# A change to a kernel

A Trainium2 kernel in raw Bass. Each change is traced through the code before it is run; then its result is given, and at the end why.

## The inputs

From the reference program:

~~~python
D_MODEL = 1024
BATCH = 1
SEQ = 512
DEPTH = 1
GRID_W = 64
CTX_LEN = 256
NA_HEADS = 8
NA_HEAD_DIM = 64
NA_WIDTH = NA_HEADS * NA_HEAD_DIM
NA_KH = 8
NA_KW = 16
NA_QB_W = 16
NA_KB_W = NA_QB_W + NA_KW
NA_NCB = GRID_W // NA_QB_W
HG_HEADS = 4
HG_DK = 128
HG_WIDTH = HG_HEADS * HG_DK
HG_CHUNK = 64
MIX_WIDTH = NA_WIDTH + HG_WIDTH
IN_COLS = 3 * NA_WIDTH + 5 * HG_WIDTH
PEER_HEADS = 8
PEER_NKEYS = 128
PEER_EXPERTS = PEER_NKEYS * PEER_NKEYS
PEER_TOPK = 16
PEER_DQ = 256
PEER_BLOCK = 128
N_MOD = 6
EPS = 1e-6
DEPTH_2 = 2
BLOCK = 128
RET_HEADS = 4
RET_DIM = 128
SB_HEADS = 8
SB_DIM = 64
DIFF_HEADS = 8
DIFF_DIM = 64
REL_BUCKETS = 32
REL_MAX_DIST = 128
D_FF = 2816
CONV_W = 3
ALPHA = (2 * DEPTH_2) ** 0.25
BETA = (8 * DEPTH_2) ** -0.25
LN_EPS = 1e-5
ROPE_BASE = 10000.0
RET_W = RET_HEADS * RET_DIM
SB_W = SB_HEADS * SB_DIM
EVEN_IN = 4 * RET_W + 3 * SB_W
EVEN_SPLITS = [RET_W, 2 * RET_W, 3 * RET_W, 4 * RET_W, 4 * RET_W + SB_W, 4 * RET_W + 2 * SB_W]
def setup_inputs(seed=0):
    out = dict(first_inputs(seed))
    for name, value in second_inputs(seed + 1).items():
        if name != "x":
            out[name + "_2"] = value
    return out
def setup_inputs(seed=0):
    import zlib
    import numpy as np
    out = dict(_drawn_inputs(seed))
    spreads = {}
    factors = {'b_mod': 4.555,
     'norm1': 4.495,
     'norm2': 13.128,
     'na_rpb': 8.0,
     'hg_lb': 4.556,
     'hg_norm': 5.717,
     'lam_q1_2': 8.0,
     'lam_k1_2': 8.0,
     'lam_q2_2': 42.44,
     'lam_k2_2': 33.528,
     'subln_g_2': 27.516,
     'conv_b_2': 6.339}
    for name, (base, spread) in spreads.items():
        noise = np.random.default_rng([zlib.crc32(name.encode()), seed]).standard_normal(out[name].shape)
        drawn = base * np.exp(spread * noise) if base else spread * noise
        out[name] = jnp.asarray(drawn.astype(out[name].dtype))
    for name, factor in factors.items():
        out[name] = (out[name] * factor).astype(out[name].dtype)
    return out
~~~

## The kernel

This version passes the check below. Parts that the changes do not touch are left out, as marked.

~~~python
from contextlib import ExitStack
import concourse.bass as bass
import numpy as np
from concourse import mybir
F32 = mybir.dt.float32
F32R = mybir.dt.float32r
U32 = mybir.dt.uint32
U8 = mybir.dt.uint8
ALU = mybir.AluOpType
ACT = mybir.ActivationFunctionType
AX = mybir.AxisListType
P = 128
D = 1024
KT = D // P
S = 512
C = 256
# ... lines 17 to 22 left out
HG_HEADS, HG_UNIT = 4, 128
# ... lines 24 to 28 left out
FT = D_FF // P
# ... lines 30 to 34 left out
LN_MIN = 2.0 ** -63
LN_EXP, SILU = "natural_log_exp_and_others", "silu_and_others"
# ... lines 37 to 66 left out
NORM_FROM = {name: KT * j for j, name in enumerate(("h1", "hc", "h2", "x2", "x3", "x4", "x5", "out"))}
PARAMS = [("norm1", KT), ("norm2", KT), ("norm_f", KT), ("b_mod", 48), ("hg_lb", 16), ("hg_norm", HG_HEADS),
# ... lines 69 to 75 left out
def build(nc, t):
    ctx = ExitStack()
    place = {}
    with ctx:
# ... lines 80 to 92 left out
        XL, XC = sb("XL", [P, KT, S]), sb("XC", [P, KT, C])
        HL, HC = sb("HL", [P, KT, S]), sb("HC", [P, KT, C])
# ... lines 95 to 105 left out
        PS = ctx.enter_context(nc.psum_tensor("PS", [P, 8 * 512], F32))
        PEER_UV = nc.dram_tensor("peer_uv", (NKEYS * NKEYS, 2 * D), F32, kind="Internal").ap()
        def bank(b, a=0, n=512):
            return PS[:, b * 512 + a:b * 512 + a + n]
        def ar(a, n):
            return AR[:, a:a + n]
        def par(name):
            a, n = PCOL[name]
            return PAR[:, a:a + n]
# ... lines 115 to 128 left out
        class Steps:
            def __init__(self, eng, s):
                self.eng, self.s, self.n = eng, s, 0
            def done(self, ins):
                ins.then_inc(self.s, 1)
                self.n += 1
            def wait(self):
                self.eng.wait_ge(self.s, self.n)
# ... lines 137 to 150 left out
        Z = [ar(12288, 3072), ar(15360, 3072)]
# ... lines 152 to 156 left out
        EW = ar(27648, 3072)
# ... lines 158 to 171 left out
        def rotary(eng, steps, src, dst, tmp):
            x1, x2 = (src.rearrange("p (n x) s -> p x n s", x=2)[:, x] for x in range(2))
            y1, y2 = (dst.rearrange("p (n x) s -> p x n s", x=2)[:, x] for x in range(2))
            cos, sin = (c.unsqueeze(1).to_broadcast([P, 2, S]) for c in (COS, SIN))
            ta, tb = (tmp[:, 1024 * j:1024 * j + 1024].rearrange("p (n s) -> p n s", n=2) for j in range(2))
            for y, c1, c2, op in ((y1, cos, sin, ALU.subtract), (y2, sin, cos, ALU.add)):
                eng.tensor_tensor(ta, x1, c1, ALU.mult)
                steps.done(eng.tensor_tensor(tb, x2, c2, ALU.mult))
                steps.wait()
                steps.done(eng.tensor_tensor(y, ta, tb, op))
                steps.wait()
# ... lines 183 to 188 left out
        BT = EW.rearrange("p (h k m) -> p h k m", h=NA_HEADS, k=NA_KH)
        HM = HLF[:, 3072:3584].bitcast(U8)
        MROWS = [ar(8192, 512), EW[:, 2048:2560], STAT[:]]
# ... lines 192 to 198 left out
        NA_STEPS = NA_HEADS // 2 * NCB
        HALVES = [slice(0, 64), slice(64, P)]
        NEGMAX, ROWSUM, ROWINV = (SMALL[:, 32 * j:32 * j + 32] for j in range(3))
        B = HLF[:, 0:3072]
# ... lines 203 to 208 stand in the diff
        Q2 = ar(6144, 2048).rearrange("p (a b) -> p a b", a=4)
        SCALL = ar(16384, 2048 * TT).rearrange("p (t a b) -> p t a b", t=TT, a=16)
        SC = [SCALL[:, j] for j in range(TT)]
        SC2 = ar(24576, 2048).rearrange("p (a b) -> p a b", a=16)
# ... lines 213 to 234 left out
        RO = EW[:, 0:2048].rearrange("p (a b) -> p a b", a=4)
        RSQ = HLF[:, 0:2048].rearrange("p (a b) -> p a b", a=4)
        RST = HLF[:, 2048:4096].rearrange("p (a b) -> p a b", a=4)
        SBL, SBP = [HLF[:, 0:SBW], EW[:, 0:SBW]], [HLF[:, SBW:2 * SBW], EW[:, SBW:2 * SBW]]
# ... lines 239 to 264 left out
        n1 = {"use": 0, **{k: sem(f"n1_{k}") for k in ("sq", "sum", "root", "scaled")}}
        rms_sems = {k: sem(f"rms_{k}") for k in ("res", "sq", "sum", "root", "scaled")}
        n2, nf = ({"use": j, **rms_sems} for j in range(2))
        ln_sems = {k: sem(f"ln_{k}") for k in ("res", "sq", "sum", "root", "scaled", "mean", "dev")}
        ln = [{"use": j, **ln_sems} for j in range(4)]
        def after(eng, s, key, n, per):
            eng.wait_ge(s[key], s["use"] * per + n)
        v_turned, eye_ready = sem("v_turned"), sem("eye_ready")
        proj = [sem(f"proj{j}_evacuated") for j in range(3)]
        na = {k: sem(f"na_{k}") for k in ("bias", "s", "max", "exp", "p", "t", "pt", "av", "o", "inv")}
        lb_ready = sem("lower_bound_ready")
        hg_sems = {k: sem(f"hg_{k}") for k in ("f", "lf", "ready", "qe", "at", "d", "e", "qk", "a", "p", "kd", "kt",
                                               "kz", "u")}
        hg = [{"use": d, **hg_sems} for d in range(2)]
# ... lines 279 to 292 left out
        up = [{"use": l, **up_sems} for l in range(2)]
# ... lines 294 to 296 left out
        def copy_rows(eng, i, done):
            rows, x = slice(COPY_ROWS * (i // 2), COPY_ROWS * (i // 2 + 1)), i % 2
# ... lines 299 to 301 left out
        def _(sp):
            sp.dma_start(XL[:], t["xl"]).then_inc(s_in, 16)
            sp.dma_start(PAR[:], t["par"]).then_inc(s_in, 16)
# ... lines 305 to 321 left out
        def _(pool):
# ... lines 323 to 329 left out
            for i in range(2 * NA_STEPS):
# ... lines 331 to 337 left out
                pool.tensor_tensor(NBM[i % 4].rearrange("p (k j) -> p k j", k=NA_KH), BT[:, h, :, QB - off:QB - off + KB],
                                   par("na_mask")[:, KB * b:KB * b + KB].unsqueeze(1).to_broadcast([P, NA_KH, KB]),
                                   ALU.add).then_inc(na["bias"], 1)
# ... lines 341 to 344 left out
            for d in range(2):
                s = hg[d]
                pool.memset(AT[d], 0.0).then_inc(s["at"], 1)
                after(pool, s, "ready", 1, 1)
                for y in range(14):
                    m, half = 1 << (y // 2), y % 2
                    if y >= 2:
                        after(pool, s, "qk", y - 1, 14)
                    bv = B[:, 1024 * half:1024 * half + 1024].rearrange("p (n m) -> p n m", m=2 * m)
                    ev = EW[:, 1024 * half:1024 * half + 1024].rearrange("p (n m) -> p n m", m=2 * m)
                    lo, hi = slice(0, m), slice(m, 2 * m)
                    n = 512 // m
                    qs, ks, ref = (hi, lo, bv[:, :, m - 1:m]) if d == 0 else (lo, hi, bv[:, :, m:m + 1])
# ... lines 358 to 368 stand in the diff
            pool.dma_start(KEYS, t["keys"]).then_inc(s_keys, 16)
            barrier(pool, 7)
            pool.wait_ge(uv_copied, 16 * (COPIES - NA_STEPS))
            pool.wait_ge(uv_copied_late, 16 * NA_STEPS)
            pool.wait_ge(chunk_used, FIRST["wq"] + 16)
            pool.wait_ge(pk_s, 16)
            for i, (tt, lo, hi) in enumerate(PARTS):
# ... lines 376 to 387 left out
            pool.wait_ge(proj[1], 8)
# ... lines 389 to 407 left out
        def _(pe):
# ... lines 409 to 412 left out
            def tile(xs, k, cols=slice(None)):
                return [x[:, k, cols] for x in xs]
            def tiles(c, n, xs, name, to, free, base=0, xs2=None, to2=None, follow=None, lead=None):
# ... lines 416 to 428 left out
                for i in range(together, n):
                    pe.wait_ge(w_split, nth_split(c + i) + 1)
                    b = base + i
                    if b >= 3:
                        if isinstance(free, dict):
                            after(pe, free, "res", b - 2, KT)
# ... lines 435 to 448 left out
            def token_tiles(c, stationary, first, free, base):
                if free is not None:
                    pe.wait_ge(free, base)
                for j in range(4):
                    pe.wait_ge(w_split, nth_split(c + j) + 1)
                    for i, (xs, cols) in enumerate(stationary):
# ... lines 455 to 460 left out
            def token_columns(n):
                return slice(P * n, P * n + P)
# ... lines 463 to 469 left out
            def add_up(b, x, k, s, ready, total):
                after(pe, s, ready, k + 1, KT)
# ... lines 472 to 492 left out
            main, side = (lambda i: bank(i % 3)), (lambda i: bank(3 + i % 3, 0, C))
            eyes = IDN_R[:].unsqueeze(1).to_broadcast([P, 4, P])
            def keep_clock(b, n):
                for _ in range(n):
                    pe.matmul(bank(b), IDN_R[:], eyes, start=True, stop=True)
# ... lines 498 to 501 left out
            total(1, SQ[:, 4096:6144].rearrange("p (k s) -> p k s", k=KT), None, C).then_inc(ctx_sum, 1)
# ... lines 503 to 508 left out
            keep_clock(5, 16)
            free = proj[0]
# ... lines 511 to 530 left out
            keep_clock(7, 8)
            barrier(pe, 2)
            def na_scores(t):
# ... lines 534 to 537 left out
                for x, r in enumerate(HALVES):
                    pe.matmul(bank(2 * (t % 2) + x, 256, 256), QT[r, pair, P * b:P * b + P], KC[r, pair, :],
                              start=True, stop=True)
                for x, r in enumerate(HALVES):
# ... lines 542 to 554 left out
            def na_values(t):
# ... lines 556 to 559 left out
                for j, w in enumerate((2 * b, 2 * b + 1, 8, 9)):
                    for x, r in enumerate(HALVES):
# ... lines 562 to 565 left out
            keep_clock(7, 6)
# ... lines 567 to 579 left out
            for d in range(2):
                s = hg[d]
                modulate(6)
                after(pe, s, "ready", 1, 1)
                for x in range(16):
                    half = x % 2
                    if x >= 2:
                        after(pe, s, "p", x - 1, 16)
                        after(pe, s, "qk", x - 1, 14)
                    for u in range(8):
                        a = (8 * half + u) * P
                        lhs, rhs = (Z[d], HQ) if x < 2 else (QK, QK)
                        mm = pe.matmul(PS[:, a:a + P], lhs[:, a:a + P], rhs[:, a:a + P], start=True, stop=True)
# ... lines 593 to 602 stand in the diff
                    mm.then_inc(s["kt"], 1)
                after(pe, s, "kz", 6, 6)
                for j in range(5):
                    for h in range(HG_HEADS):
                        u, n = unit(d, j, h)
                        mm = pe.matmul(bank(j, P * h, P), Z[d][:, u * P:u * P + P], IV[:, n, P * h:P * h + P],
# ... lines 609 to 611 left out
            for h in range(HG_HEADS):
# ... lines 613 to 621 left out
            for h in range(HG_HEADS):
# ... lines 623 to 628 left out
            keep_clock(1, 8)
            tiles(FIRST["out"], KT, MIXS, "mix1", main, n2, follow=rms(n2))
            passing(pe, 7)
            keep_clock(5, 22)
# ... lines 633 to 664 left out
            for k in range(KT):
                if k >= 3:
                    after(pe, nf, "res", k - 2, KT)
# ... lines 668 to 673 left out
            keep_clock(5, 13)
            free = proj[1]
# ... lines 676 to 680 left out
            keep_clock(7, 8)
            barrier(pe, 10)
            def rt_scores(t):
# ... lines 684 to 686 left out
                for x in range(2):
                    a = 2 * pair + x
                    for y, r in enumerate(HALVES):
# ... lines 690 to 715 left out
            keep_clock(0, 12)
            barrier(pe, 11)
            def sb_scores(h):
# ... lines 719 to 727 left out
                def diagonal(j):
                    score(j, SBK_TURNED, SBQ_TURNED, other, b, P * j, slice(P * j, P * j + P), j == 0)
                score(1, SBK, SBQ, own, b + 2, 0, slice(256, S), True)
                diagonal(0)
                score(0, SBK, SBQ, own, b + 1, 0, slice(128, S), True)
# ... lines 733 to 735 left out
                score(2, SBK, SBQ, own, b + 2, 256, slice(384, S), False).then_inc(st["z"], 1)
            def sb_weights(h):
# ... lines 738 to 741 left out
                def add(bb, at, n, lhs, a):
# ... lines 743 to 746 left out
                pe.matmul(bank(b, 0, 512), IDN_R[:], npast.unsqueeze(1).to_broadcast([P, 4, P]), start=False, stop=True,
                          skip_group_check=True)
                add(0, 0, 512, ntri, 0)
                add(1, 0, 384, ntri, 512)
                add(2, 0, 384, ntri, 896)
                add(1, 0, 384, none, 128)
                add(1, 128, 256, none, 896)
                add(1, 256, 128, none, 1152)
                add(2, 0, 256, none, 256)
                add(2, 128, 128, none, 1152)
                add(2, 256, 128, none, 384).then_inc(st["w"], 1)
# ... lines 758 to 836 left out
            keep_clock(4, 8)
# ... lines 838 to 842 left out
            def df_scores(i):
# ... lines 844 to 849 left out
                q, k = slice(P * ib, P * ib + P), slice(0, n)
                to = [bank(2 * (i % 2) + x, 0, n) for x in range(2)]
                for x in range(2):
                    for m, y in enumerate(STRIPS):
                        pe.matmul(to[x], IDN_R[:], y[h // 4][:, h % 4, S - n:S], start=(m == 0), stop=False)
                for a, b, last in ((DQH[:, h], DKH[h], False), (DQH[:, h], DKL[:, h], False), (DQL[:, h], DKH[h], True)):
                    for x in range(2):
                        r = slice(64 * x, 64 * x + 64)
                        mm = pe.matmul(to[x], a[r, q], b[r, k], start=False, stop=last)
# ... lines 859 to 877 left out
            for i in range(n_df + 3):
                if i < n_df:
                    df_scores(i)
                if i < 3:
                    keep_clock(6, 6)
# ... lines 883 to 898 left out
            keep_clock(0, 6)
            for h in range(2):
                turn_head(h)
            keep_clock(0, 8)
# ... lines 903 to 905 left out
            keep_clock(5, 15)
# ... lines 907 to 909 left out
        def _(act):
# ... lines 911 to 913 left out
            def root(out, src, scale, eps):
                steps.done(act.activation(out, src, ACT.Ln, scale=scale, bias=par(eps)))
                steps.wait()
                return act.activation(out, out, ACT.Exp, scale=-0.5)
            def rms(s, gain, shift, to):
                act.preload_act_table_set(LN_EXP)
                for k in range(KT):
                    after(act, s, "res", k + 1, KT)
                    act.activation(ar(S * k, S), XL[:, k, :], ACT.Square).then_inc(s["sq"], 1)
                after(act, s, "sum", 1, 1)
                root(STAT[:], bank(6), 1.0 / D, "eps").then_inc(s["root"], 1)
                scale(s, gain, shift, to)
            def scale(s, gain, shift, to):
                for k in range(KT):
                    after(act, s, "scaled", k + 1, KT)
                    act.activation(to[:, k, :], HL[:, k, :], ACT.Identity, scale=gain(k), bias=shift(k)).then_inc(norm_out, 1)
            def layer_norm(s, g, b):
                act.preload_act_table_set(LN_EXP)
                for k in range(KT):
                    after(act, s, "dev", k + 1, KT)
                    act.activation(ar(S * k, S), HL[:, k, :], ACT.Square).then_inc(s["sq"], 1)
                after(act, s, "sum", 1, 1)
                root(STAT[:], bank(7), 1.0 / D, "ln_eps").then_inc(s["root"], 1)
                scale(s, lambda k: g[:, k:k + 1], lambda k: b[:, k:k + 1], XL)
            def evacuate_rows(n, c, b):
                act.wait_ge(rows_clear, (1, 2, 2)[n])
                for q in range(4):
                    chunk(c + 4 * q + 3)
                    rows = slice(32 * q, 32 * q + 2)
                    act.activation(MROWS[n][rows, :], bank(b)[rows, :], ACT.Copy).then_inc(mod_rows, 1)
# ... lines 944 to 946 left out
            act.activation(CS[:], par("cc"), ACT.Silu).then_inc(cs_ready, 1)
            act.preload_act_table_set(LN_EXP)
# ... lines 949 to 951 left out
            root(SMALL[:], bank(1, 0, C), 1.0 / D, "eps").then_inc(ctx_root, 1)
# ... lines 953 to 960 left out
            free = proj[0]
            b = 0
            def done(ins):
                ins.then_inc(free, 1)
            for i in range(4):
                chunk(FIRST["q"] + i)
                done(act.activation(QT[:, i, :].rearrange("p (b r c) -> p r b c", b=NCB, r=ROWS),
                                    bank(b % 3).rearrange("p (r b c) -> p r b c", r=ROWS, b=NCB), ACT.Copy,
                                    scale=0.125))
                b += 1
            for i in range(4):
                chunk(FIRST["k"] + i)
                act.activation(KL[:, i, :], bank(b % 3), ACT.Copy)
                done(act.activation(KC[:, i, :], bank(3 + b % 3, 0, C), ACT.Copy))
                b += 1
            for i in range(4):
                chunk(FIRST["v"] + i)
                for w in range(NCB):
                    act.activation(VW[:, i, 2 * P * w:2 * P * w + 2 * P].rearrange("p (r j) -> p r j", r=ROWS),
                                   bank(b % 3).rearrange("p (r w) -> p r w", r=ROWS)[:, :, KC0[w]:KC0[w] + KB], ACT.Copy)
                done(act.activation(VC[:, i, :], bank(3 + b % 3, 0, C), ACT.Copy))
                b += 1
            for i in range(4):
                chunk(FIRST["hq"] + i)
                done(act.activation(HQ[:, 512 * i:512 * i + 512], bank(b % 3), ACT.Silu))
                b += 1
            for i in range(10):
# ... lines 988 to 993 stand in the diff
                    act.activation(Z[d][:, 512 * i:512 * i + 512], bank(b % 3), ACT.Sigmoid)
                    done(act.activation(Z[d][:, 2048 + C * i:2048 + C * i + C], bank(3 + b % 3, 0, C), ACT.Sigmoid))
                    b += 1
            chunk(FIRST["i"] + 3)
            for i in range(6):
                done(act.activation(IV[:, i, :], bank(i), ACT.Copy))
                b += 1
            for i in range(4):
# ... lines 1002 to 1007 stand in the diff
                    for x in range(2):
                        act.wait_ge(na["t"], 2 * t + x - 3)
                        if t >= 3:
                            act.wait_ge(na["av"], t - 2)
                        act.activation(NPT[x], bank(4 + x), ACT.Copy).then_inc(na["pt"], 1)
                if t < NA_STEPS:
                    for x in range(2):
# ... lines 1015 to 1017 left out
                            act.wait_ge(na["t"], i - 3)
                        act.activation(NP_[i % 4], bank(2 * (t % 2) + x), ACT.Exp, bias=NEGMAX[:, i:i + 1],
                                       accum_out=ROWSUM[:, i:i + 1]).then_inc(na["exp"], 1)
            barrier(act, 3)
# ... lines 1022 to 1047 stand in the diff
                act.activation(HLF[:, 2048 + 512 * h:2560 + 512 * h], bank(h), ACT.Square).then_inc(ho["sq"], 1)
            for h in range(HG_HEADS):
                act.wait_ge(ho["sum"], h + 1)
                root(EW[:, 512 * h:512 * h + 512], bank((4, 5, 1, 0)[h]), 1.0 / P, "eps").then_inc(ho["root"], 1)
            evacuate_rows(1, FIRST["mod2"], 6)
# ... lines 1053 to 1056 left out
            for i in range(16 + 2):
                if i < 16:
# ... lines 1059 to 1061 left out
                    act.activation(Q2[:, i % 4, :], bank(i % 3), ACT.Copy).then_inc(wq_evac, 1)
                if i >= 2:
                    q = i - 2
                    if q < 2 * TT:
                        tt, half = divmod(q, 2)
                        act.wait_ge(ht_full, q + 1)
                        act.activation(HT[:, tt, 512 * half:512 * half + 512], bank(3 + q % 3), ACT.Copy).then_inc(ht_evac, 1)
                    act.wait_ge(pk_s, q + 1)
                    act.activation(SCALL[:, :, q, :], bank(6 + q % 2).rearrange("p (t b) -> p t b", t=TT),
                                   ACT.Copy).then_inc(pk_sc, 1)
            def top_exp(i):
                lo, hi = PARTS[i][1:]
                act.wait_ge(pk_top, i + 1)
                act.activation(EXPV[:, lo:hi], EXPV[:, lo:hi], ACT.Exp).then_inc(pk_exp, 1)
            top_exp(0)
            for tt in range(TT):
                for j in range(0, SLOTS, 2):
# ... lines 1079 to 1081 left out
                    for i, (tile_of, lo, hi) in enumerate(PARTS):
# ... lines 1083 to 1087 left out
                    for x in range(2):
                        act.activation(WEIGHT[:, n + x:n + x + 1], GA[:, n + x:n + x + 1], ACT.Copy,
                                       scale=GATE[:, n + x:n + x + 1]).then_inc(weight_ready, 1)
                    for x in range(2):
# ... lines 1092 to 1094 left out
                        act.activation(DIAG[:, (n + x) % NDIAG, :], IDN[:], ACT.Copy,
                                       scale=WEIGHT[:, n + x:n + x + 1]).then_inc(diag_ready, 1)
                act.wait_ge(row_used, SLOTS * (tt + 1))
                for x in range(2):
                    act.activation(PO[:, tt, 512 * x:512 * x + 512], bank(2 * (tt % 2) + x), ACT.Copy).then_inc(po_evac, 1)
            barrier(act, 8)
            rms(nf, lambda k: par("norm_f")[:, k:k + 1], lambda k: 0.0, XL)
            barrier(act, 9)
            free = proj[1]
            b = 0
            for name, dst, func, by in (("rq", RQ, ACT.Copy, 1.0), ("rk", RK, ACT.Copy, 1.0), ("rg", RG, ACT.Silu, 1.0),
                                        ("sq", SBQ, ACT.Copy, 0.125), ("sk", SBK, ACT.Copy, 1.0)):
# ... lines 1107 to 1110 left out
            for name, dst, first in (("rv", RV, 4), ("sv", SV, 0)):
                chunk(FIRST[name] + 3)
                for i in range(TT):
                    act.activation(dst[:, i, :], bank(first + i), ACT.Copy).then_inc(free, 1)
            barrier(act, 10)
            act.preload_act_table_set(LN_EXP)
            for h in range(RET_HEADS):
                act.wait_ge(rt["av"], 2 * TT * (h // 2) + 2 * TT - 1 + h % 2)
                act.activation(RO[:, h, :], bank(3 + h % 2), ACT.Copy).then_inc(rt["o"], 1)
# ... lines 1120 to 1128 left out
            def sb_exp(h):
# ... lines 1130 to 1132 left out
                act.activation(SBA[h % 3][:, 0:512], bank(3 * (h % 2)), ACT.Exp)
                act.activation(tail(SBA[h % 3]), wide(3 * (h % 2) + 1), ACT.Exp).then_inc(st["a"], 1)
            for h in range(SB_HEADS):
# ... lines 1136 to 1141 left out
                steps.wait()
                steps.done(act.activation(x, x, ACT.Exp, scale=-1.0))
                steps.wait()
                act.activation(x, x, ACT.Ln, bias=par("one")).then_inc(st["l"], 1)
# ... lines 1146 to 1152 left out
            def ffn(l):
# ... lines 1154 to 1165 left out
                act.preload_act_table_set(SILU)
# ... lines 1167 to 1176 left out
            free = proj[2]
            b = 0
            for x in range(2):
                chunk(FIRST["dv"] + 4 * x + 3)
                for i in range(TT):
                    act.activation(DV[:, i, 512 * x:512 * x + 512], bank(4 - 4 * x + i), ACT.Copy).then_inc(dv_evac, 1)
            barrier(act, 15)
            act.wait_ge(df["lams"], 1)
            act.activation(LAMS[:, 2:4], bank(7, 0, 2), ACT.Exp).then_inc(df["lame"], 1)
# ... lines 1186 to 1189 left out
            for i in range(n_df + 4):
                if i < n_df:
# ... lines 1192 to 1195 left out
                    for x in range(2):
                        act.activation(DP[i % 3][x][:, 0:n], bank(2 * (i % 2) + x, 0, n), ACT.Exp,
                                       bias=DNM[:, 2 * i + x:2 * i + x + 1],
                                       accum_out=DRS[:, 2 * i + x:2 * i + x + 1]).then_inc(df["exp"], 1)
                if 2 <= i < n_df + 2:
# ... lines 1201 to 1205 left out
                    act.activation(DWT[k % 2][:, 0:n], bank(4 + k % 2, 0, n), ACT.Copy).then_inc(df["wt"], 1)
                if i >= 4:
                    k = i - 4
                    act.wait_ge(df["av"], k + 1)
                    act.activation(DO[:, k // TT, P * (k % TT):P * (k % TT) + P], bank(6 + k % 2, 0, P), ACT.Copy,
# ... lines 1211 to 1220 left out
        def _(dve):
            steps = Steps(dve, dve_step)
            def split_chunk(c, g=0, per=0):
# ... lines 1224 to 1228 left out
                dve.tensor_tensor(lo, x, hi.bitcast(F32), ALU.subtract).then_inc(w_split, 1)
            ahead = NSLOT - 1
            def first_chunks(name):
                for c in range(ahead):
                    split_chunk(FIRST[name] + c)
# ... lines 1234 to 1236 left out
            def split_tile(x, hi, lo, to, n=1):
                steps.done(dve.tensor_copy(hi, x))
                steps.wait()
                dve.tensor_tensor(lo, x, hi.bitcast(F32), ALU.subtract).then_inc(to, n)
# ... lines 1241 to 1246 left out
            def finish(s, src, name, x, parts):
                after(dve, s, "root", 1, 1)
# ... lines 1249 to 1255 left out
            def layer_norm(s, early, name, x, parts):
                after(dve, s, "mean", 1, 1)
                for k in range(KT):
                    dve.scalar_tensor_tensor(HL[:, k, :], bank(6), -1.0 / D, XL[:, k, :], ALU.mult,
                                             ALU.add).then_inc(s["dev"], 1)
# ... lines 1261 to 1270 left out
            def add_bias(n, b):
                a = 16 * n
                dve.wait_ge(mod_turned, n + 1)
                return dve.tensor_tensor(MOD[:, a:a + 16, :].rearrange("p (q j) x -> p q j x", q=4), turned_rows(b),
                                         par("b_mod")[:, a:a + 16].rearrange("p (q j) -> p q j", q=4).unsqueeze(3
                                         ).to_broadcast([P, 4, 4, 2]), ALU.add)
            first_chunks("q")
            add_bias(0, 6).then_inc(mod_ready, 1)
            dve.wait_ge(mod_ready, 1)
            dve.scalar_tensor_tensor(A1[:], MOD[:, 8:16, :], 1.0,
                                     par("norm1").unsqueeze(2).to_broadcast([P, KT, 2]), ALU.add, ALU.mult
                                     ).then_inc(mod_ready, 1)
            for k in range(KT):
                split_norm("h1", k, HL, H1S)
# ... lines 1285 to 1293 stand in the diff
                    for x in range(2):
                        i = 2 * t + x
                        dve.wait_ge(na["s"], i + 1)
                        dve.tensor_reduce(NEGMAX[:, i:i + 1], bank(2 * (t % 2) + x), AX.X, ALU.max,
# ... lines 1298 to 1304 left out
                        dve.tensor_scalar(NP_[k % 4], NP_[k % 4], ROWINV[:, k:k + 1], None, ALU.mult).then_inc(na["p"], 1)
                if t >= 3:
                    pair, b = divmod(t - 3, NCB)
                    dve.wait_ge(na["av"], t - 2)
                    dve.tensor_copy(MIX[:, pair, :].rearrange("p (r w) -> p r w", r=ROWS)[:, :, QB * b:QB * b + QB],
# ... lines 1310 to 1330 stand in the diff
                    dve.tensor_tensor_scan(turn(B[:, P * u:P * u + P]), ONES[:], turn(EW[:, P * u:P * u + P]), 0.0,
                                           ALU.mult, ALU.add)
                dve.tensor_scalar(Z[d], Z[d], -1.0, 1.0, ALU.mult, ALU.add).then_inc(s["ready"], 1)
                after(dve, s, "qe", 1, 2)
                dve.tensor_tensor(QE[d], QE[d], HQ, ALU.mult)
                after(dve, s, "at", 1, 1)
                def take(x):
                    lv, a = x // 2, 1024 * (x % 2)
                    after(dve, s, "a", x + 1, 16)
                    mask = HM[:, (8 * d + lv) * P:(8 * d + lv + 1) * P].unsqueeze(1).to_broadcast([P, 8, P])
                    dve.copy_predicated(AT[d][:, a:a + 1024].rearrange("p (u t) -> p u t", u=8), mask,
                                        PS[:, a:a + 1024].rearrange("p (u t) -> p u t", u=8)).then_inc(s["p"], 1)
                take(0)
                for y in range(14):
                    m, a = 1 << (y // 2), 1024 * (y % 2)
# ... lines 1346 to 1360 stand in the diff
                    upd = bank(j).rearrange("p (h v) -> p h v", h=HG_HEADS)
                    if j == 0:
                        steps.done(dve.tensor_copy(SS[d][:, :, slot(d, 0), :], upd))
                    else:
                        for h in range(HG_HEADS):
                            u = unit(d, j, h)[0]
                            steps.done(dve.scalar_tensor_tensor(SS[d][:, h, slot(d, j), :], SS[d][:, h, slot(d, j - 1), :],
                                                                EB[d][:, u:u + 1], upd[:, h, :], ALU.mult, ALU.add))
# ... lines 1369 to 1381 stand in the diff
                steps.done(add_bias(n, n + 2))
            steps.wait()
            steps.done(dve.scalar_tensor_tensor(A2[:].unsqueeze(2), MOD[:, 32:40, 0:1], 1.0, par("norm2").unsqueeze(2),
                                                ALU.add, ALU.mult))
            for k in range(KT):
# ... lines 1387 to 1389 left out
                dve.scalar_tensor_tensor(XL[:, k, :], bank(k % 3), MOD[:, 16 + k, 0:1], XL[:, k, :], ALU.mult,
                                         ALU.add).then_inc(n2["res"], 1)
            first_chunks("wq")
# ... lines 1393 to 1403 left out
            def first_keys(tt, queries, between):
# ... lines 1405 to 1410 left out
                steps.wait()
# ... lines 1412 to 1415 left out
                steps.wait()
# ... lines 1417 to 1419 left out
                steps.wait()
# ... lines 1421 to 1423 left out
                steps.wait()
            def best_pairs(i, between):
# ... lines 1426 to 1429 left out
                heads, cols = range(h0, h1), slice(lo, hi)
                both = slice(2 * lo, 2 * hi)
# ... lines 1432 to 1434 left out
                steps.done(dve.tensor_tensor(cand[:, h0:h1].rearrange("p h (a b) -> p h a b", a=TOPK),
                                             vv[:, :, 0, :].unsqueeze(3).to_broadcast(grid),
                                             vv[:, :, 1, :].unsqueeze(2).to_broadcast(grid), ALU.add))
                steps.wait()
# ... lines 1439 to 1442 left out
                steps.wait()
# ... lines 1444 to 1447 left out
                steps.wait()
# ... lines 1449 to 1451 left out
                steps.wait()
# ... lines 1453 to 1456 left out
                dve.tensor_tensor(by_head(EXPV), TOP[:, h0:h1], TOP[:, h0:h1, 0:1].to_broadcast([P, h1 - h0, TOPK]),
                                  ALU.subtract).then_inc(pk_top, 1)
                steps.wait()
                steps.done(dve.tensor_scalar(POSH[:, cols], POS[:, cols], 4, None, ALU.logical_shift_right))
                steps.done(dve.tensor_scalar(POSL[:, cols], POS[:, cols], 15, None, ALU.bitwise_and))
                steps.wait()
                steps.done(dve.tensor_copy(POSHF[:, cols], POSH[:, cols]))
                steps.done(dve.tensor_copy(POSLF[:, cols], POSL[:, cols]))
                steps.wait()
                ranks = par("iota").unsqueeze(1).to_broadcast([P, n, TOPK])
                keys = I16F.rearrange("p (h x a) -> p h x a", x=2, a=TOPK)[:, h0:h1]
                for e, rank in ((eq, POSHF), (eq2, POSLF)):
                    steps.done(dve.tensor_tensor(e.rearrange("p (n a) -> p n a", a=TOPK),
                                                 rank[:, cols].unsqueeze(2).to_broadcast([P, n, TOPK]), ranks, ALU.is_equal))
                    between(2)
                steps.wait()
                for x, e in enumerate((eq, eq2)):
                    ev = e.rearrange("p (h k a) -> p h k a", k=TOPK, a=TOPK)
                    steps.done(dve.tensor_tensor(ev, ev, keys[:, :, x, :].unsqueeze(2).to_broadcast(grid), ALU.mult))
                    between(2)
                steps.wait()
                for e, sel in ((eq, SEL1), (eq2, SEL2)):
                    steps.done(dve.tensor_reduce(sel[:, cols], e.rearrange("p (n a) -> p n a", a=TOPK), AX.X, ALU.add))
                    between(2)
                steps.wait()
                one = slice(SLOTS * tt + lo, SLOTS * tt + hi)
                dve.scalar_tensor_tensor(IDX[:, one], SEL1[:, cols], float(NKEYS), SEL2[:, cols], ALU.mult,
                                         ALU.add).then_inc(pk_idx, 1)
# ... lines 1485 to 1487 left out
                steps.done(dve.tensor_reduce(total, by_head(EXPV), AX.X, ALU.add))
                steps.wait()
                steps.done(dve.reciprocal(total, total))
                steps.wait()
                dve.tensor_tensor(GATE[:, one].rearrange("p (h k) -> p h k", k=TOPK), by_head(EXPV),
                                  total.unsqueeze(2).to_broadcast([P, h1 - h0, TOPK]), ALU.mult).then_inc(gate_ready, 1)
# ... lines 1494 to 1509 left out
            for k in range(KT):
                dve.wait_ge(po_t, k + 1)
                dve.scalar_tensor_tensor(XL[:, k, :], bank(k % 3), MOD[:, 40 + k, 0:1], XL[:, k, :], ALU.mult,
                                         ALU.add).then_inc(nf["res"], 1)
            first_chunks("rq")
# ... lines 1515 to 1520 left out
            dve.wait_ge(proj[1], 4)
# ... lines 1522 to 1533 left out
            for h in range(RET_HEADS):
                dve.wait_ge(rt["sum"], h + 1)
                dve.scalar_tensor_tensor(RO[:, h, :], bank(h), -1.0 / P, RO[:, h, :], ALU.mult, ALU.add
                                         ).then_inc(rt["dev"], 1)
            for h in range(RET_HEADS):
                dve.wait_ge(rt["root"], h + 1)
                steps.done(dve.tensor_tensor(RO[:, h, :], RO[:, h, :], RST[:, h, :], ALU.mult))
                steps.wait()
# ... lines 1542 to 1550 left out
            for h in range(SB_HEADS):
# ... lines 1552 to 1555 left out
                steps.wait()
                diag = x[:, 0:512].rearrange("p (n s) -> p n s", n=4)
                dve.tensor_tensor(diag, diag, PAST.unsqueeze(1).to_broadcast([P, 4, P]), ALU.mult).then_inc(st["read"], 1)
# ... lines 1559 to 1579 left out
            def ffn(l, *norm):
                u, cw, c0 = up[l], PCOL["conv_w"][0] + 3 * 2 * FT * l, FIRST[f"up{l}"]
                def pair(g, j):
                    for x in (2 * j, 2 * j + 1):
                        split_chunk(c0 + x + ahead, g, BLK)
                        dve.wait_ge(u["c"], g * BLK + (2 * FT * l + x + 1))
                        dve.scalar_tensor_tensor(HL[:, x, 1:S], bank(x % 4, 0, S - 1),
                                                 PAR[:, bass.ds(g * BLK + (cw + 2 * FT + x), 1)], HL[:, x, 1:S],
                                                 ALU.mult, ALU.add).then_inc(u["half"], 1)
                        dve.wait_ge(u["half"], g * BLK + (2 * FT * l + x + 1))
                        dve.scalar_tensor_tensor(HL[:, x, 2:S], bank(x % 4, 0, S - 2),
                                                 PAR[:, bass.ds(g * BLK + (cw + x), 1)], HL[:, x, 2:S],
                                                 ALU.mult, ALU.add).then_inc(u["evac"], 1)
# ... lines 1593 to 1598 left out
                    dve.tensor_tensor(lo, x, hi.bitcast(F32), ALU.subtract).then_inc(u["act"], 1)
# ... lines 1600 to 1604 left out
                def ready(k):
                    last = FT * k + FT - 1
                    if last % BLK == BLK - 1:
                        dve.wait_ge(chunk_used, FIRST[f"down{l}"] + last // BLK + 1)
# ... lines 1609 to 1619 left out
            for c in range(16):
# ... lines 1621 to 1623 left out
                if c >= 8 + DLATE:
                    dve.tensor_copy(DK[:, h, :], bank(c % 3)).then_inc(proj[2], 1)
                else:
                    hi, lo = (DKH[h], DKL[:, h, :]) if c >= 8 else (DQH[:, h, :], DQL[:, h, :])
                    steps.done(dve.tensor_scalar(hi, bank(c % 3), by, None, ALU.mult))
                    steps.wait()
                    dve.scalar_tensor_tensor(lo, bank(c % 3), by, hi.bitcast(F32), ALU.mult, ALU.subtract
                                             ).then_inc(proj[2], 1)
# ... lines 1632 to 1642 left out
            for i in range(n_df + 5):
# ... lines 1644 to 1649 left out
                if 1 <= i <= n_df:
# ... lines 1651 to 1653 left out
                    steps.wait()
                    r1 = DRI[:, 2 * k + 1:2 * k + 2]
                    steps.done(dve.scalar_tensor_tensor(r1, r1, NLAM, DRS[:, 2 * k:2 * k + 1], ALU.mult, ALU.mult))
                    steps.wait()
                    p0, p1 = (DP[k % 3][x][:, 0:P * (k % TT + 1)] for x in range(2))
                    dve.scalar_tensor_tensor(p0, p1, r1, p0, ALU.mult, ALU.add).then_inc(df["w"], 1)
# ... lines 1660 to 1678 left out
            for h in range(DIFF_HEADS):
# ... lines 1680 to 1682 left out
                steps.wait()
# ... lines 1684 to 1795 left out
~~~

## The check

Each version is built for the chip and then run in the instruction-level simulator with its race detector on. The run must end, and the outputs must be finite and agree with the reference within bounds. A version can fail by a data race, a semaphore race, a deadlock, NaN or inf, wrong values, a read of memory that it has not written, or a refusal by the build. The simulator fills memory that was never written with NaN and refuses most reads of bytes that still belong to an earlier tile.

## Change 1, to the kernel above

~~~diff
--- before.py
+++ after.py
@@ -203,6 +203,7 @@
         QE, AT, QK = [ar(0, 2048), ar(2048, 2048)], [ar(4096, 2048), ar(6144, 2048)], ar(8192, 2048)
         SS = [x.rearrange("p (h n v) -> p h n v", h=HG_HEADS, n=TT) for x in (XCF, HCF)]
         EB = [SMALL[:, 128 + 24 * d:152 + 24 * d] for d in range(2)]
+        HG_BLOCKS = (4, 5, 0, 1, 2, 3)
         LB, OML = SMALL[:, 176:184], SMALL[:, 184:192]
         HT = ar(0, 4096).rearrange("p (a b) -> p a b", a=TT)
         KEYS = ar(4096, 2048).rearrange("p (a b) -> p a b", a=16)
@@ -358,11 +359,14 @@
                     ref = ref.to_broadcast([P, n, m])
                     pool.tensor_tensor(ev[:, :, qs], bv[:, :, qs], ref, ALU.subtract)
                     pool.tensor_tensor(ev[:, :, ks], ref, bv[:, :, ks], ALU.subtract).then_inc(s["d"], 1)
-                after(pool, s, "qk", 14, 14)
                 bu, last = B.rearrange("p (u s) -> p u s", u=24), (P - 1 if d == 0 else 0)
-                pool.tensor_tensor(EW.rearrange("p (u s) -> p u s", u=24),
-                                   bu[:, :, last:last + 1].to_broadcast([P, 24, P]), bu,
-                                   ALU.subtract).then_inc(s["d"], 1)
+                eu = EW.rearrange("p (u s) -> p u s", u=24)
+                for n, b in enumerate(HG_BLOCKS):
+                    if n in (2, 4):
+                        after(pool, s, "qk", 13 if n == 2 else 14, 14)
+                    u = slice(4 * b, 4 * b + 4)
+                    pool.tensor_tensor(eu[:, u], bu[:, u, last:last + 1].to_broadcast([P, 4, P]), bu[:, u],
+                                       ALU.subtract).then_inc(s["d"], 1)
                 barrier(pool, 4 + d)
             pool.memset(MROWS[1], 0.0).then_inc(rows_clear, 1)
             barrier(pool, 6)
@@ -593,10 +597,13 @@
                     mm.then_inc(s["a"], 1)
                     if x % 2 == 1:
                         modulate(1)
-                keep_clock(5, 24)
-                after(pe, s, "kd", 1, 1)
-                after(pe, s, "p", 16, 16)
-                for b in range(6):
+                keep_clock(3, 6)
+                for n, b in enumerate(HG_BLOCKS):
+                    if n == 2:
+                        after(pe, s, "p", 16, 16)
+                    if 2 <= n < 5:
+                        keep_clock(3, 2)
+                    after(pe, s, "kd", n + 1, 6)
                     for j in range(4):
                         a = 512 * b + P * j
                         mm = pe.transpose(PS[:, a:a + P], EW[:, a:a + P], IDN[:])
@@ -988,6 +995,8 @@
                 act.wait_ge(v_turned, i + 1)
                 done(act.activation(V[:, i, :], bank(b % 3), ACT.Copy))
                 b += 1
+            act.wait_ge(lb_ready, 1)
+            act.activation(LB, LB, ACT.Sigmoid).then_inc(lb_ready, 1)
             for d, name in enumerate(("zf", "zb")):
                 for i in range(4):
                     chunk(FIRST[name] + i)
@@ -1002,6 +1011,7 @@
                 chunk(FIRST["g"] + i)
                 done(act.activation(G[:, i, :], bank(b % 3), ACT.Silu))
                 b += 1
+            act.preload_act_table_set(LN_EXP)
             barrier(act, 2)
             for t in range(NA_STEPS + 2):
                 if t >= 2:
@@ -1022,26 +1032,28 @@
             for d in range(2):
                 s = hg[d]
                 if d == 0:
-                    act.wait_ge(lb_ready, 1)
-                    act.activation(LB, LB, ACT.Sigmoid).then_inc(lb_ready, 1)
-                after(act, s, "f", 1, 1)
-                act.activation(EW, EW, ACT.Ln).then_inc(s["lf"], 1)
+                    act.activation(EW, Z[0], ACT.Ln).then_inc(s["lf"], 1)
                 after(act, s, "ready", 1, 1)
                 act.activation(QE[d], B[:, 0:2048], ACT.Exp).then_inc(s["qe"], 1)
                 last = P - 1 if d == 0 else 0
                 act.activation(EB[d].unsqueeze(2), B.rearrange("p (u s) -> p u s", u=24)[:, :, last:last + 1],
                                ACT.Exp).then_inc(s["qe"], 1)
                 for y in range(14):
-                    after(act, s, "d", y + 1, 15)
+                    after(act, s, "d", y + 1, 20)
                     e = EW[:, 1024 * (y % 2):1024 * (y % 2) + 1024]
                     act.activation(e, e, ACT.Exp).then_inc(s["e"], 1)
-                after(act, s, "d", 15, 15)
-                act.activation(EW, EW, ACT.Exp).then_inc(s["e"], 1)
-                for b in range(6):
-                    after(act, s, "kt", b + 1, 6)
-                    act.activation(Z[d][:, 512 * b:512 * b + 512], bank(b), ACT.Copy).then_inc(s["kz"], 1)
+                for n in range(6 + 2):
+                    if n < 6:
+                        after(act, s, "d", 15 + n, 20)
+                        e = EW[:, 512 * HG_BLOCKS[n]:512 * HG_BLOCKS[n] + 512]
+                        act.activation(e, e, ACT.Exp).then_inc(s["e"], 1)
+                    if n >= 2:
+                        b = HG_BLOCKS[n - 2]
+                        after(act, s, "kt", n - 1, 6)
+                        act.activation(Z[d][:, 512 * b:512 * b + 512], bank(b), ACT.Copy).then_inc(s["kz"], 1)
+                if d == 0:
+                    act.activation(EW, Z[1], ACT.Ln).then_inc(s["lf"], 1)
                 barrier(act, 4 + d)
-            act.preload_act_table_set(LN_EXP)
             for h in range(HG_HEADS):
                 act.wait_ge(ho["o"], h + 1)
                 act.activation(HLF[:, 512 * h:512 * h + 512], bank(h), ACT.Copy)
@@ -1285,9 +1297,24 @@
             for k in range(KT):
                 split_norm("hc", k, HC, HCS)
             barrier(dve, 1)
+            lb0 = par("hg_lb")
+            dve.tensor_tensor(LB, lb0[:, 0:8], lb0[:, 8:16], ALU.subtract).then_inc(lb_ready, 1)
             chunks("q", ahead)
             for name in ("k", "v", "hq", "zf", "zb", "i", "g"):
                 chunks(name)
+            dve.wait_ge(lb_ready, 2)
+            steps.done(dve.tensor_scalar(OML, LB, -1.0, 1.0, ALU.mult, ALU.add))
+            dve.wait_ge(proj[0], 34)
+            steps.wait()
+            for d in range(2):
+                for h in range(HG_HEADS):
+                    c = HG_HEADS * d + h
+                    for a, n in ((512 * h, 512), (2048 + C * h, C)):
+                        steps.done(dve.tensor_scalar(Z[d][:, a:a + n], Z[d][:, a:a + n], OML[:, c:c + 1],
+                                                     LB[:, c:c + 1], ALU.mult, ALU.add))
+            steps.wait()
+            for d in range(2):
+                dve.tensor_scalar(Z[d], Z[d], LN_MIN, None, ALU.max)
             barrier(dve, 2)
             for t in range(NA_STEPS + 3):
                 if t < NA_STEPS:
@@ -1310,21 +1337,9 @@
                                     bank(6 + (t - 3) % 2, 0, P).rearrange("p (r w) -> p r w", r=ROWS)
                                     ).then_inc(na["o"], 1)
             barrier(dve, 3)
-            lb0 = par("hg_lb")
-            dve.tensor_tensor(LB, lb0[:, 0:8], lb0[:, 8:16], ALU.subtract).then_inc(lb_ready, 1)
-            dve.wait_ge(lb_ready, 2)
-            steps.done(dve.tensor_scalar(OML, LB, -1.0, 1.0, ALU.mult, ALU.add))
             dve.wait_ge(masks_ready, 1)
             for d in range(2):
                 s = hg[d]
-                steps.wait()
-                for h in range(HG_HEADS):
-                    c = HG_HEADS * d + h
-                    for a, n in ((512 * h, 512), (2048 + C * h, C)):
-                        steps.done(dve.tensor_scalar(Z[d][:, a:a + n], Z[d][:, a:a + n], OML[:, c:c + 1],
-                                                     LB[:, c:c + 1], ALU.mult, ALU.add))
-                steps.wait()
-                dve.tensor_scalar(EW, Z[d], LN_MIN, None, ALU.max).then_inc(s["f"], 1)
                 after(dve, s, "lf", 1, 1)
                 turn = (lambda x: x) if d == 0 else (lambda x: x[:, ::-1])
                 for u in range(24):
@@ -1346,15 +1361,18 @@
                     view = lambda x: x[:, a:a + 1024].rearrange("p (n m) -> p n m", m=2 * m)
                     lo, hi = slice(0, m), slice(m, 2 * m)
                     qs, ks = (hi, lo) if d == 0 else (lo, hi)
-                    after(dve, s, "e", y + 1, 15)
+                    after(dve, s, "e", y + 1, 20)
                     after(dve, s, "a", y + 1, 16)
                     dve.tensor_tensor(view(QK)[:, :, qs], view(EW)[:, :, qs], view(HQ)[:, :, qs], ALU.mult)
                     dve.tensor_tensor(view(QK)[:, :, ks], view(EW)[:, :, ks], view(Z[d])[:, :, ks],
                                       ALU.mult).then_inc(s["qk"], 1)
                     take(y + 1)
-                take(15)
-                after(dve, s, "e", 15, 15)
-                dve.tensor_tensor(EW, EW, Z[d], ALU.mult).then_inc(s["kd"], 1)
+                for n, b in enumerate(HG_BLOCKS):
+                    if n == 2:
+                        take(15)
+                    e, z = (x[:, 512 * b:512 * b + 512] for x in (EW, Z[d]))
+                    after(dve, s, "e", 15 + n, 20)
+                    dve.tensor_tensor(e, e, z, ALU.mult).then_inc(s["kd"], 1)
                 after(dve, s, "qe", 2, 2)
                 for j in range(5):
                     after(dve, s, "u", j + 1, 5)
@@ -1369,13 +1387,13 @@
                     steps.wait()
                 barrier(dve, 4 + d)
             split_mix(*range(4))
-            first_chunks("out")
             for h in range(HG_HEADS):
                 o, r = HLF[:, 512 * h:512 * h + 512], EW[:, 512 * h:512 * h + 512]
                 dve.wait_ge(ho["root"], h + 1)
                 steps.done(dve.tensor_tensor(o, o, r, ALU.mult))
                 steps.wait()
                 dve.scalar_tensor_tensor(MIX[:, 4 + h, :], o, par("hg_norm")[:, h:h + 1], G[:, h, :], ALU.mult, ALU.mult)
+            first_chunks("out")
             barrier(dve, 6)
             split_mix(*range(4, KT))
             for n in (1, 2):
~~~

### Trace

1. The hunks in order.
 - Views: adds `HG_BLOCKS = (4, 5, 0, 1, 2, 3)`.
 - Pool: one `EW` subtraction over 24 units becomes six 4-unit ones. `s["d"]` goes from 15 to 20 per direction; the waits are `qk` 13 at n=2 and 14 at n=4.
 - PE: `keep_clock(5, 24)` becomes `keep_clock(3, 6)`. The wait `p` 16 moves to n == 2, `keep_clock(3, 2)` appears at n = 2, 3, 4, and `kd` is counted to 6.
 - Act, projections: Sigmoid of `LB` moves before zf; the `LN_EXP` preload moves before barrier 2.
 - Act, HG loop: Ln reads `Z[0]` directly, `e` counts to 20, the copies to `Z[d]` are interleaved, and Ln of `Z[1]` is issued at the end of d = 0.
 - DVE: `LB`, `OML` and the gate on `Z` move before barrier 2; `s["f"]` goes. `kd` is split in six, and `take(15)` moves to n == 2.
 - DVE: `first_chunks("out")` moves below the `ho` loop.

2. Pool blocks. The level writes touch `EW[:, 1024 * half:...+1024]`, so columns 0 to 2047. Blocks 4 and 5 are columns 2048 to 3071, which only the scan read; Pool has waited on `ready`, which DVE increments after its scans. Blocks 0 and 1 are half 0, last read at y = 12, whose `qk` increment is the 13th: `qk` 13 covers it. Blocks 2 and 3 are half 1, last read at y = 13: `qk` 14 covers it. The count is 14 + 6 = 20, matching `after(act, s, "d", 15 + n, 20)`, with d = 1 starting from 20. This hunk is consistent.

3. `e` and `kd`. Act gives 14 increments from y and 6 from n. DVE waits for y + 1 up to 14, then 15 + n up to 20. `kd` is counted 1 to 6 by DVE and waited as n + 1 by PE in the same block order. No count is short.

4. PE transposes and the PSUM banks. The score loop writes `PS[:, a:a + P]` with `a = (8 * half + u) * P`. Since `bank(b)` is `PS[:, b * 512 + a:...]`, half 0 is columns 0 to 1023, banks 0 and 1. Half 1 is columns 1024 to 2047, banks 2 and 3. For x = 0 the output is in banks 0 and 1; for x = 7 (u = 0 to 7, a = 1024 to 1920) it is in banks 2 and 3; for x = 15, half = 1, it is again in banks 2 and 3, followed by `mm.then_inc(s["a"], 1)`, which makes `a` 16 for d = 0.
 The consumer is `take(15)`: `a = 1024 * (x % 2)` is 1024, it waits for `a` 16, and it reads `PS[:, 1024:2048]` into `AT[d]`, raising `p` to 16.

5. Question: does anything make PE hold back `keep_clock(3, 6)` until `take(15)` has read bank 3? The helper is `pe.matmul(bank(b), IDN_R[:], eyes, start=True, stop=True)`, with `eyes` four by 128 wide, so each call writes columns 1536 to 2047 in full. The last waits for DVE in the loop, at x = 15, are `p` 14 and `qk` 14; `p` 14 is the count raised by `take(13)`. After the x = 15 matmuls comes `modulate(1)`, then the six clock matmuls with no wait printed ahead of them. The wait `after(pe, s, "p", 16, 16)` now stands at n == 2, after these matmuls and after the transposes of blocks 4 and 5.
 In the earlier version the clock matmuls went to bank 5, which the scores do not use, so the position of the `p` wait did not matter to them.

6. The reader's side. `take(15)` is now issued at n == 2, after `kd` for blocks 4 and 5, which wait for `e` 15 and 16. None of those depends on PE passing or not passing the clock matmuls. PE may run all six right after raising `a` to 16, while DVE waits for the Exp of block 4. Then bank 3 holds identity blocks when `copy_predicated` reads it. On another schedule DVE reads while PE writes the same bank. The PSUM page of the Trainium skill says that the hardware does not arbitrate such a pair and that PE write against VectorE read on one bank and quadrant is a collision. PE's own order places the write after the x = 15 score; it gives no order against the DVE read. The write and the read share only `a` 16 as a common predecessor, so nothing orders them. This holds for d = 0 and again for d = 1.

7. The later `keep_clock(3, 2)` calls at n = 2, 3, 4 come after `p` 16, and block 3 is transposed into bank 3 only at n = 5. These are clear. Transposes to banks 4 and 5 before `p` 16 do not meet the scores; block 0 onwards waits for `p` 16.

8. Act copies into `Z[d]`. At n = 2, Act copies bank 4 after `kt` 1, which follows `kd` 1, so DVE has finished with that block of `Z[d]`. For blocks 0 to 3, `kt` 3 and up follow `kd` 3, and DVE issues that after all its `qk` reads of `Z[d]`. PE reads of `Z[d]` occur at x < 2, ahead of the transposes in order. Ln into `EW` at the end of d = 0 follows `kt` 6, so every transpose has read `EW`. `lf` reaches 2, which is what d = 1 waits for.

9. Gate moved early. `proj[0]` at the wait: q, k, v, hq give 16, the ten `V` copies 26, zf and zb 34, which matches the literal. `LB` is written by DVE (`lb_ready` 1), sigmoided by Act (2), then read by DVE; Act waits for 1 only after DVE issues it ahead of the chunks, so there is no cycle. `OML` is covered by `steps.wait()`. The clamp in place on `Z` alters 1 - Z by at most 2^-63. The clamp's completion is left to `barrier(dve, 2)`, whose body is left out; the old code leaned on `barrier(dve, 6)` likewise between writing `MIX` and `split_mix` reading it, which fits a barrier that covers completion.

10. `first_chunks("out")` below the `ho` loop keeps the order of splits, and the `ho` chain runs through PE sums and Act roots. No printed line there needs an out chunk, so no cycle is visible.

11. Weighing: the unordered bank 3 access between the clock matmuls and `take(15)` exists on every schedule, since no semaphore connects them, and it comes already in HG direction 0. Overwritten scores would also spoil values, but the race detector should meet the unordered pair first. The expected failure is a data race in PSUM bank 3.

Verdict before the run: it fails with a data race (chance of passing: 4 in 100).

### Result

The version failed with a data race.

~~~text
PsumBankConflict: PSUM bank conflict (core 0): DVE READ(PS) and the earlier PE WRITE(PS) both use PSUM bank 3, partitions 0-31, and nothing orders them: the earlier instruction is PE instruction #2013 and engine DVE is only synchronized with PE instructions through #2002.
Prior Instruction I-5073 :  PE Matmult out=[dt.float32@PS_set+1536:[[4096, 128], [1, 512]]] in=[dt.float32r@IDN_R_set:[[128, 128], [0, 4], [1, 128]], dt.float32r@IDN_R_set:[[128, 128], [1, 128]]] start_tensor_calc=True stop_tensor_calc=True tile_size=(128, 128) tile_position=(0, 0) 
Current Instruction I-18089 : DVE CopyPredicated wait:S[hg_a]>=16 out=[dt.float32@AR_set+5120:[[30720, 128], [1, 1024]]] in=[dt.uint8@HL_set+13184:[[16384, 128], [0, 8], [1, 128]], dt.float32@PS_set+1024:[[4096, 128], [1, 1024]]]  update:S[hg_p]++1
~~~

## Trying a fix

Steps 5 and 6 found it: PE #2013, the clock matmul writing `PS_set+1536`, is bank 3, while DVE's `CopyPredicated` is `take(15)`, synchronized only through #2002 by `hg_a` 16. A repair needs a bank outside 0 to 3; bank 5 keeps the early transposes.

~~~diff
--- before.py
+++ after.py
@@ -598,5 +598,5 @@
                     if x % 2 == 1:
                         modulate(1)
-                keep_clock(3, 6)
+                keep_clock(5, 6)
                 for n, b in enumerate(HG_BLOCKS):
                     if n == 2:
~~~

The scores use banks 0 to 3, and the version before the change ran its clock matmuls into bank 5 at this same point. Block 5 is transposed there later in PE order, and Act copies it only after that transpose's `kt`. The `keep_clock(3, 2)` calls stay behind `p` 16. No count changes. The remaining risk is a second fault, hidden so far, in the split blocks or in the part of `AR` that the early gate writes. Chance of passing: 87 in 100.

The patched version passed the check.

The pass confirms that the conflict is gone and that no second fault shows; it does not test any hunk alone, and the patched version was not run on a chip. The patch cures the fault: the six clock matmuls ahead of the `p` 16 wait leave the score banks, and those that stay in bank 3 are behind that wait, with no wait added. "A repair needs a bank outside 0 to 3" is too strong: `p` 16 awaited before the clock matmuls would also order them, at the price of early transposes.

## Why change 1 failed

The deciding rule is in the PSUM page of the Trainium skill, and the message enforces it: two engines on one bank and quadrant must be ordered. The earlier kernel also ran its clock matmuls before the `p` wait; bank 5 protected them, since no score uses it. By that page a run on the chip goes wrong when the two overlap, with a collision error and mostly wrong reads; even without overlap, identity blocks could replace the scores (not run).

The trace in hindsight. The trace's verdict was right, for the right cause; steps 4 to 6 decided it.

Step 8 is false in "PE reads of `Z[d]` occur at x < 2, ahead of the transposes in order". PE also reads `Z[d][:, u * P:u * P + P]` in the update loop, after the transposes; `after(pe, s, "kz", 6, 6)` guards that read, so its finding stands.

Step 9 inferred the body of `barrier`, which is left out, and step 10 could judge only printed lines. The patched version passed with the early gate on `Z`, the split counts and the moved `first_chunks("out")` in place, so in the simulator they hold together; none was tested alone. No second fault was named, and none showed.

To carry over. When filler matmuls move to another PSUM bank, or a wait moves below them, find the accesses of the other engines to that bank and check that each is ordered against the filler writes, by a wait or a chain of waits. A read of data that is already in the bank must be ordered before the first filler write.
